# Reordering the sliding-window score matmuls of the prompt attention and narrowing the low-part matmul to half of the contraction rows

A Trainium2 kernel in Tile, reviewed for correctness before it was run.

## The reference

~~~python
import math
import jax, jax.numpy as jnp
from jax import lax
import numpy as np
D_MODEL = 1024
BATCH = 1
SEQ = 4096
DEPTH = 1
DEC_BATCH = 8
DEC_SEQ = 1
PAST_LEN = 4096
PAGE_SIZE = 128
D_MIX = D_MODEL
D_RNN = D_MIX // 2
N_RNN_BLOCKS = 8
RNN_BLOCK = D_RNN // N_RNN_BLOCKS
CONV_W = 4
LRU_C = 8.0
D_ATT = D_MIX - D_RNN
HEAD_DIM = 64
N_HEADS = D_ATT // HEAD_DIM
N_KV_HEADS = 2
GROUP = N_HEADS // N_KV_HEADS
KV_DIM = N_KV_HEADS * HEAD_DIM
WINDOW = 128
N_BUCKETS = 32
MAX_DISTANCE = 128
EPS = 1e-6
NEG_INF = -1e30
SPLITS = (D_RNN, 2 * D_RNN, 2 * D_RNN + D_ATT, 2 * D_RNN + D_ATT + KV_DIM, 2 * D_RNN + D_ATT + 2 * KV_DIM)
D_IN = 2 * D_RNN + 2 * D_ATT + 2 * KV_DIM
kernel_name = 'hymba_rglru_swa_sink_decode_step'
def rms_norm(x, g):
    xf = x.astype(jnp.float32)
    y = xf * lax.rsqrt(jnp.mean(xf * xf, axis=-1, keepdims=True) + EPS)
    return (y * g.astype(jnp.float32)).astype(x.dtype)
def t5_bucket(dist):
    dist = jnp.maximum(dist, 0)
    max_exact = N_BUCKETS // 2
    d = jnp.maximum(dist, 1).astype(jnp.float32)
    large = max_exact + (jnp.log(d / max_exact) / math.log(MAX_DISTANCE / max_exact)
                         * (N_BUCKETS - max_exact)).astype(jnp.int32)
    large = jnp.minimum(large, N_BUCKETS - 1)
    return jnp.where(dist < max_exact, dist, large)
def rel_bias_from_dist(dist, rel_bias):
    b = rel_bias.astype(jnp.float32)[t5_bucket(dist)]
    return jnp.moveaxis(b, -1, 0).reshape(N_KV_HEADS, GROUP, *dist.shape)
def softmax_with_sink(s, sinks):
    sk = jnp.broadcast_to(sinks.astype(jnp.float32).reshape(N_KV_HEADS, GROUP, 1, 1), s.shape[:-1] + (1,))
    p = jax.nn.softmax(jnp.concatenate([s, sk], axis=-1), axis=-1)
    return p[..., :-1]
def window_attention_prompt(q, k, v, sinks, rel_bias):
    B, S = q.shape[:2]
    nb = S // WINDOW
    qb = q.astype(jnp.float32).reshape(B, nb, WINDOW, N_KV_HEADS, GROUP, HEAD_DIM) * (HEAD_DIM ** -0.5)
    pad = jnp.zeros((B, WINDOW, N_KV_HEADS, HEAD_DIM), jnp.float32)
    kp = jnp.concatenate([pad, k.astype(jnp.float32)], axis=1).reshape(B, nb + 1, WINDOW, N_KV_HEADS, HEAD_DIM)
    vp = jnp.concatenate([pad, v.astype(jnp.float32)], axis=1).reshape(B, nb + 1, WINDOW, N_KV_HEADS, HEAD_DIM)
    kb = jnp.concatenate([kp[:, :-1], kp[:, 1:]], axis=2)
    vb = jnp.concatenate([vp[:, :-1], vp[:, 1:]], axis=2)
    qi = jnp.arange(WINDOW)[:, None]
    kj = jnp.arange(2 * WINDOW)[None, :]
    dist = qi + WINDOW - kj
    band = (dist >= 0) & (dist < WINDOW)
    has_prev = (jnp.arange(nb)[:, None, None] > 0) | (kj >= WINDOW)[None]
    mask = band[None] & has_prev
    bias = rel_bias_from_dist(dist, rel_bias)
    s = jnp.einsum('bnqhgd,bnkhd->bnhgqk', qb, kb) + bias[None, None]
    s = jnp.where(mask[None, :, None, None], s, NEG_INF)
    p = softmax_with_sink(s, sinks)
    o = jnp.einsum('bnhgqk,bnkhd->bnqhgd', p, vb)
    return o.reshape(B, S, D_ATT)
def window_attention_sample(q, k, v, k_buf, v_buf, sinks, rel_bias):
    B, T = q.shape[:2]
    wb = k_buf.shape[1]
    kc = jnp.concatenate([k_buf.astype(k.dtype), k], axis=1)
    vc = jnp.concatenate([v_buf.astype(v.dtype), v], axis=1)
    qf = q.astype(jnp.float32).reshape(B, T, N_KV_HEADS, GROUP, HEAD_DIM) * (HEAD_DIM ** -0.5)
    qi = jnp.arange(T)[:, None]
    kj = jnp.arange(wb + T)[None, :]
    dist = qi + wb - kj
    mask = (dist >= 0) & (dist < WINDOW)
    bias = rel_bias_from_dist(dist, rel_bias)
    s = jnp.einsum('bqhgd,bkhd->bhgqk', qf, kc.astype(jnp.float32)) + bias[None]
    s = jnp.where(mask[None, None, None], s, NEG_INF)
    p = softmax_with_sink(s, sinks)
    o = jnp.einsum('bhgqk,bkhd->bqhgd', p, vc.astype(jnp.float32))
    return o.reshape(B, T, D_ATT), kc[:, T:], vc[:, T:]
def causal_conv(x, conv_state, w, b):
    T = x.shape[1]
    xp = jnp.concatenate([conv_state.astype(x.dtype), x], axis=1)
    y = b.astype(x.dtype) + w[0].astype(x.dtype) * xp[:, 0:T]
    for tap in range(1, CONV_W):
        y = y + w[tap].astype(x.dtype) * xp[:, tap:tap + T]
    return y, xp[:, T:]
def rg_lru(x, h0, w_a, b_a, w_x, b_x, lam):
    B, T, _ = x.shape
    xf = x.astype(jnp.float32)
    xb = xf.reshape(B, T, N_RNN_BLOCKS, RNN_BLOCK)
    r = jax.nn.sigmoid(jnp.einsum('btni,nij->btnj', xb, w_a.astype(jnp.float32)).reshape(B, T, D_RNN)
                       + b_a.astype(jnp.float32))
    i = jax.nn.sigmoid(jnp.einsum('btni,nij->btnj', xb, w_x.astype(jnp.float32)).reshape(B, T, D_RNN)
                       + b_x.astype(jnp.float32))
    log_a = -LRU_C * r * jax.nn.softplus(-lam.astype(jnp.float32))
    a = jnp.exp(log_a)
    bx = jnp.sqrt(-jnp.expm1(2.0 * log_a)) * (i * xf)
    def combine(left, right):
        a1, b1 = left
        a2, b2 = right
        return a1 * a2, a2 * b1 + b2
    a_cum, b_cum = lax.associative_scan(combine, (a, bx), axis=1)
    h = a_cum * h0.astype(jnp.float32)[:, None] + b_cum
    return h, h[:, -1]
def decoder_layer(x, conv_state, h0, k_buf, v_buf, win_buf, rel_bias,
                  norm_pre, norm_post, w_in, conv_w, conv_b, w_gate_a, b_gate_a,
                  w_gate_x, b_gate_x, lru_lambda, attn_sinks, w_out):
    B, T, _ = x.shape
    xn = rms_norm(x, norm_pre)
    proj = jnp.einsum('btd,de->bte', xn, w_in.astype(xn.dtype))
    x_rnn, g_rnn, q, k, v, g_att = jnp.split(proj, SPLITS, axis=-1)
    xc, new_conv = causal_conv(x_rnn, conv_state, conv_w, conv_b)
    h, h_last = rg_lru(xc, h0, w_gate_a, b_gate_a, w_gate_x, b_gate_x, lru_lambda)
    rnn_out = h * jax.nn.silu(g_rnn.astype(jnp.float32))
    q = q.reshape(B, T, N_HEADS, HEAD_DIM)
    k = k.reshape(B, T, N_KV_HEADS, HEAD_DIM)
    v = v.reshape(B, T, N_KV_HEADS, HEAD_DIM)
    if k_buf is None:
        att = window_attention_prompt(q, k, v, attn_sinks, rel_bias)
        new_k, new_v = k[:, T - win_buf:], v[:, T - win_buf:]
    else:
        att, new_k, new_v = window_attention_sample(q, k, v, k_buf, v_buf, attn_sinks, rel_bias)
    att_out = att * jax.nn.silu(g_att.astype(jnp.float32))
    mix = jnp.concatenate([rnn_out, att_out], axis=-1).astype(x.dtype)
    out = jnp.einsum('bte,ed->btd', mix, w_out.astype(x.dtype))
    y = x + rms_norm(out, norm_post)
    return y, new_conv, h_last, new_k, new_v
def setup_inputs(seed: int = 0) -> dict:
    key = jax.random.key(seed)
    ks = jax.random.split(key, 20)
    win_buf = min(WINDOW, PAST_LEN)
    nrm = jax.random.normal
    x_prompt = nrm(ks[0], (BATCH, SEQ, D_MODEL), jnp.float32)
    x_sample = nrm(ks[1], (DEC_BATCH, DEC_SEQ, D_MODEL), jnp.float32)
    state_conv = nrm(ks[2], (DEPTH, DEC_BATCH, CONV_W - 1, D_RNN), jnp.float32)
    state_rnn = 0.5 * nrm(ks[3], (DEPTH, DEC_BATCH, D_RNN), jnp.float32)
    cache_k_win = nrm(ks[4], (DEPTH, DEC_BATCH, win_buf, N_KV_HEADS, HEAD_DIM), jnp.float32)
    cache_v_win = nrm(ks[5], (DEPTH, DEC_BATCH, win_buf, N_KV_HEADS, HEAD_DIM), jnp.float32)
    norm_pre = 1.0 + 0.05 * nrm(ks[6], (DEPTH, D_MODEL), jnp.float32)
    norm_post = 1.0 + 0.05 * nrm(ks[7], (DEPTH, D_MODEL), jnp.float32)
    w_in = nrm(ks[8], (DEPTH, D_MODEL, D_IN), jnp.float32) * D_MODEL ** -0.5
    conv_w = nrm(ks[9], (DEPTH, CONV_W, D_RNN), jnp.float32) * CONV_W ** -0.5
    conv_b = 0.01 * nrm(ks[10], (DEPTH, D_RNN), jnp.float32)
    w_gate_a = nrm(ks[11], (DEPTH, N_RNN_BLOCKS, RNN_BLOCK, RNN_BLOCK), jnp.float32) * RNN_BLOCK ** -0.5
    b_gate_a = 0.01 * nrm(ks[12], (DEPTH, D_RNN), jnp.float32)
    w_gate_x = nrm(ks[13], (DEPTH, N_RNN_BLOCKS, RNN_BLOCK, RNN_BLOCK), jnp.float32) * RNN_BLOCK ** -0.5
    b_gate_x = 0.01 * nrm(ks[14], (DEPTH, D_RNN), jnp.float32)
    a0 = jax.random.uniform(ks[15], (DEPTH, D_RNN), jnp.float32, minval=0.9, maxval=0.999)
    s = a0 ** (1.0 / LRU_C)
    lru_lambda = jnp.log(s) - jnp.log1p(-s)
    attn_sinks = 0.5 * nrm(ks[16], (DEPTH, N_HEADS), jnp.float32)
    rel_bias = 0.1 * nrm(ks[17], (N_BUCKETS, N_HEADS), jnp.float32)
    w_out = nrm(ks[18], (DEPTH, D_MIX, D_MODEL), jnp.float32) * D_MIX ** -0.5
    return {'x_prompt': x_prompt, 'x_sample': x_sample, 'state_conv': state_conv, 'state_rnn': state_rnn,
            'cache_k_win': cache_k_win, 'cache_v_win': cache_v_win,
            'norm_pre': norm_pre, 'norm_post': norm_post, 'w_in': w_in, 'conv_w': conv_w, 'conv_b': conv_b,
            'w_gate_a': w_gate_a, 'b_gate_a': b_gate_a, 'w_gate_x': w_gate_x, 'b_gate_x': b_gate_x,
            'lru_lambda': lru_lambda, 'attn_sinks': attn_sinks, 'rel_bias': rel_bias, 'w_out': w_out}
def reference(x_prompt, x_sample, state_conv, state_rnn, cache_k_win, cache_v_win,
              norm_pre, norm_post, w_in, conv_w, conv_b, w_gate_a, b_gate_a, w_gate_x, b_gate_x,
              lru_lambda, attn_sinks, rel_bias, w_out):
    win_buf = cache_k_win.shape[2]
    y_prompt, y_sample = x_prompt, x_sample
    conv_p, rnn_p, kw_p, vw_p = [], [], [], []
    conv_s, rnn_s, kw_s, vw_s = [], [], [], []
    for l in range(DEPTH):
        lw = (norm_pre[l], norm_post[l], w_in[l], conv_w[l], conv_b[l], w_gate_a[l], b_gate_a[l],
              w_gate_x[l], b_gate_x[l], lru_lambda[l], attn_sinks[l], w_out[l])
        zc = jnp.zeros((y_prompt.shape[0], CONV_W - 1, D_RNN), y_prompt.dtype)
        zh = jnp.zeros((y_prompt.shape[0], D_RNN), jnp.float32)
        y_prompt, c, h, kw, vw = decoder_layer(y_prompt, zc, zh, None, None, win_buf, rel_bias, *lw)
        conv_p.append(c)
        rnn_p.append(h)
        kw_p.append(kw)
        vw_p.append(vw)
        y_sample, c, h, kw, vw = decoder_layer(y_sample, state_conv[l], state_rnn[l], cache_k_win[l],
                                               cache_v_win[l], win_buf, rel_bias, *lw)
        conv_s.append(c)
        rnn_s.append(h)
        kw_s.append(kw)
        vw_s.append(vw)
    new_conv_prompt = jnp.stack(conv_p)
    new_rnn_prompt = jnp.stack(rnn_p)
    new_k_win_prompt = jnp.stack(kw_p)
    new_v_win_prompt = jnp.stack(vw_p)
    new_conv_sample = jnp.stack(conv_s)
    new_rnn_sample = jnp.stack(rnn_s)
    new_k_win_sample = jnp.stack(kw_s)
    new_v_win_sample = jnp.stack(vw_s)
    return (y_prompt, y_sample, new_conv_prompt, new_rnn_prompt, new_k_win_prompt, new_v_win_prompt,
            new_conv_sample, new_rnn_sample, new_k_win_sample, new_v_win_sample)
_drawn_inputs = setup_inputs
def setup_inputs(seed=0):
    import zlib
    import numpy as np
    out = dict(_drawn_inputs(seed))
    spreads = {}
    factors = {'b_gate_a': 8.0, 'b_gate_x': 8.0, 'attn_sinks': 8.0, 'rel_bias': 3.755}
    for name, (base, spread) in spreads.items():
        noise = np.random.default_rng([zlib.crc32(name.encode()), seed]).standard_normal(out[name].shape)
        drawn = base * np.exp(spread * noise) if base else spread * noise
        out[name] = __import__('jax').numpy.asarray(drawn.astype(out[name].dtype))
    for name, factor in factors.items():
        out[name] = (out[name] * factor).astype(out[name].dtype)
    return out
~~~

## The kernel before

This version passed the check below.

Parts that the change does not touch are left out, as marked.

~~~python
import math
from contextlib import ExitStack
import concourse.bass as bass
import concourse.tile as tile
from concourse import mybir
from concourse.masks import make_identity
from concourse._compat import with_exitstack
F32 = mybir.dt.float32
F32R = mybir.dt.float32r
U8 = mybir.dt.uint8
AF = mybir.ActivationFunctionType
ALU = mybir.AluOpType
P = 128
D = 1024
KD = D // P
DR = 512
HD = 64
NH = 8
EPS = 1e-6
BIG = 1e30
NSAMP = 8
SEQ = 4096
STEP = 384
A_ORDER = "P1 L P0 P2 R1 X0 R0 P3 X1 R2 X2 R3 S X3".split()
B_FIRST = "V Q0 K Q1 U00 U01 Q2 Q3 G0 U02 U10 G1 U11 U12 M00 M01 G2 G3 M02 X M10 M11 M12".split()
B_ORDER = "Q0 Q1 K Q2 V U00 U01 Q3 U02 U10 G0 U11 G2 G1 M00 M01 M02 U12 G3 M10 M11 M12 X".split()
# ... lines 27 to 31 left out
def hymba_kernel(ctx: ExitStack, tc: tile.TileContext, ins, outs):
# ... lines 33 to 43 left out
    NCH = len(chunks)
    act = nc.scalar.activation
    const = ctx.enter_context(tc.tile_pool(name="const", bufs=1))
    wpool = ctx.enter_context(tc.tile_pool(name="wpool", bufs=8))
    xpool = ctx.enter_context(tc.tile_pool(name="xpool", bufs=12))
    stage = ctx.enter_context(tc.tile_pool(name="stage", bufs=2))
    dram = ctx.enter_context(tc.tile_pool(name="dram", bufs=1, space=bass.MemoryType.DRAM))
    pcms = [tc.tile_pool(name=n, bufs=1, space=bass.MemoryType.PSUM) for n in ("psa0", "psa1", "psa2")]
    ps = [c.__enter__() for c in pcms]
    def ps_mm(n):
        if phase[0] == "A":
            return ps[0].tile([P, 512], F32, tag="mm", name=n, bufs=4)
        return ps[2].tile([P, 512], F32, tag="mm", name=n, bufs=2)
    def ps_s(n):
        if phase[0] == "A":
            return ps[1].tile([P, 1024], F32, tag="s", name=n, bufs=1)
        return ps[0].tile([P, 1024], F32, tag="s", name=n, bufs=2)
    def ps_t(n):
        if phase[0] == "A":
            return ps[2].tile([P, 512], F32, tag="t", name=n, bufs=2)
        return ps[1].tile([P, 512], F32, tag="t", name=n, bufs=1)
    def ps_v(n):
        if phase[0] == "A":
            return ps_t(n)
        return ps[1].tile([P, 512], F32, tag="v", name=n, bufs=1)
    phase = ["A"]
    xT_d = [dram.tile([P, 2, KD, n + s], F32, name=f"xT_d{i}") for i, (_, n, s) in enumerate(chunks)]
    mix_d = [dram.tile([P, KD, n + s], F32, name=f"mix_d{i}") for i, (_, n, s) in enumerate(chunks)]
    rb_d = dram.tile([NH, 256], F32, name="rb_d")
    ident = const.tile([P, P], F32, name="ident")
    make_identity(nc, ident)
    def load_w(src, n, pool, bufs=None, spare=None, eng=nc.vector, fast=False):
        ws = (spare or stage).tile([P, KD, P], F32, tag="ws", name=f"ws_{n}")
        nc.sync.dma_start(ws, src)
        wh = pool.tile([P, KD, P], F32R, tag="wh", name=f"wh_{n}", bufs=bufs)
        wl = pool.tile([P, KD, P], F32R, tag="wl", name=f"wl_{n}", bufs=bufs)
        if fast:
            nc.vector.tensor_copy(wh, ws)
        else:
            act(wh, ws, AF.Copy)
        eng.tensor_sub(wl, ws, wh)
        return wh, wl
    def load_w_in(m, pool=None, bufs=None, spare=None, eng=nc.vector, fast=False):
        return load_w(w_in_v[:, :, m * P:(m + 1) * P], f"in{m}", pool or wpool, bufs, spare, eng, fast)
    def load_w_out(e):
        return load_w(w_out_v[:, e, :].rearrange("p (k c) -> p k c", c=P), f"out{e}", wpool, eng=nc.gpsimd)
    def mm3(out, wh, wl, xh, xl, first, last):
        nc.tensor.matmul(out, wh, xh, start=first, stop=False)
        nc.tensor.matmul(out, wh, xl, start=False, stop=False)
        nc.tensor.matmul(out, wl, xh, start=False, stop=last)
    def project(w, xs, W, n):
        pm = ps_mm(n)
# ... lines 96 to 98 left out
    mhalf = const.tile([P, 1], F32, name="mhalf")
# ... lines 100 to 103 left out
    def root(pool, ss, rows, n):
        rs = pool.tile([P, 1], F32, tag="rs", name=f"rs_{n}", bufs=4)
        nc.gpsimd.tensor_tensor(rs[:rows], ss[:rows], mhalf[:rows], op=ALU.pow)
        return rs
    def load_A(pool, ci):
# ... lines 109 to 113 left out
        for j, (src, rows, off) in enumerate(tiles):
            xs = pool.tile([P, D], F32, tag="xs", name=f"xs_{ci}_{j}", bufs=4)
            nc.sync.dma_start(xs[:rows], src)
            ss = pool.tile([P, 1], F32, tag="ss", name=f"ss_{ci}_{j}", bufs=4)
            if ci == 0 and j == 1:
                sq = pal.tile([P, D], F32, tag="uu", name=f"sq_{ci}_{j}", bufs=1)
                nc.vector.tensor_tensor_reduce(sq[:rows], xs[:rows], xs[:rows], op0=ALU.mult, op1=ALU.add,
                                               scale=1.0 / D, scalar=0.0, accum_out=ss[:rows])
            else:
                sq = pool.tile([P, D], mybir.dt.bfloat16, tag="sq", name=f"sq_{ci}_{j}", bufs=1)
                act(sq[:rows], xs[:rows], AF.Square, scale=1.0 / 32.0, accum_out=ss[:rows])
            rs = rstd(pool, ss, rows, f"{ci}_{j}")
            if ci == 0:
                nc.vector.tensor_scalar(xs[:rows], xs[:rows], rs[:rows], None, op0=ALU.mult)
            else:
                nc.gpsimd.tensor_scalar(xs[:rows], xs[:rows], rs[:rows], 1.0, op0=ALU.mult, op1=ALU.mult)
            xn.append((xs, rows, off))
        return xn
    def prep_A(ci, xn, ks, out):
        t0, npt, ns = chunks[ci]
        W = npt + ns
        for k in ks:
            pt = (ps_t if k % 2 else ps_v)(f"pt_{ci}_{k}")
            for xs, rows, off in xn:
                nc.tensor.transpose(pt[:, off:off + rows], xs[:rows, k * P:(k + 1) * P], ident[:rows, :rows])
            h = xpool.tile([P, STEP], F32R, tag="xh", name=f"xh_{ci}_{k}")[:, :W]
            l = xpool.tile([P, STEP], F32R, tag="xl", name=f"xl_{ci}_{k}")[:, :W]
# ... lines 141 to 145 left out
    def split_x(src, W, n, on_act=False, half=False):
        h = xpool.tile([P, STEP], F32R, tag="xh", name=f"xh_{n}")
        l = xpool.tile([P, STEP], F32R, tag="xl", name=f"xl_{n}")
        if on_act:
            act(h[:, :W], src, AF.Copy, scale=0.5 if half else 1.0)
        else:
            nc.vector.tensor_copy(h[:, :W], src)
        if half:
            nc.vector.scalar_tensor_tensor(l[:, :W], src, 0.5, h[:, :W], op0=ALU.mult, op1=ALU.subtract)
        else:
            nc.vector.tensor_sub(l[:, :W], src, h[:, :W])
        return h[:, :W], l[:, :W]
    cms = [tc.tile_pool(name=n, bufs=1) for n in ("pa_late", "pa", "prep")]
    pal, pa, prep = [c.__enter__() for c in cms]
    xn = load_A(prep, 0)
    def project2(w1, w2, xs, W, n, wait=False):
        p1, p2 = ps_mm(n + "_1"), ps_mm(n + "_2")
        if wait:
            for low in (False, True):
                for k in range(KD):
                    for pm, w in ((p1, w1), (p2, w2)):
                        if low:
                            nc.tensor.matmul(pm[:, :W], w[1][:, k, :], xs[0][k], start=False, stop=k == KD - 1)
                        else:
                            nc.tensor.matmul(pm[:, :W], w[0][:, k, :], xs[0][k], start=k == 0, stop=False)
                            nc.tensor.matmul(pm[:, :W], w[0][:, k, :], xs[1][k], start=False, stop=False)
            return p1, p2
        for k in range(KD):
# ... lines 174 to 176 left out
    grow = stage.tile([KD, P], F32, tag="xf", name="grow", bufs=4)
# ... lines 178 to 180 left out
    gpre = const.tile([P, KD], F32, name="gpre")
    nc.vector.tensor_copy(gpre, cp0[:, 0:KD])
    AORDER = [m for item in A_ORDER if item[0] == "P" for m in (int(item[1]), 4 + int(item[1]))]
    wA = {m: load_w_in(m, eng=nc.gpsimd, fast=True) for m in AORDER[:2]}
    xA = ([], [])
    prep_A(0, xn, range(KD), xA)
    crow = stage.tile([32, P], F32, tag="xf", name="crow", bufs=4)
# ... lines 188 to 194 left out
    cT = const.tile([P, 32], F32, name="cT")
# ... lines 196 to 199 left out
    hba = const.tile([P, 4], F32, name="hba")
    hbx = const.tile([P, 4], F32, name="hbx")
    nc.vector.tensor_scalar(hba, cT[:, 20:24], 0.5, None, op0=ALU.mult)
    nc.vector.tensor_scalar(hbx, cT[:, 24:28], 0.5, None, op0=ALU.mult)
    sp2 = const.tile([P, 4], F32, name="sp2")
    sp4n = const.tile([P, 4], F32, name="sp4n")
    spt = prep.tile([P, 20, 4], F32, name="spt")
# ... lines 207 to 236 left out
    xrprev = [None] * 4
    lo, hi = slice(0, HD), slice(HD, P)
    def proj_A(pool, ci, c, ws, xs):
        t0, npt, ns = chunks[ci]
        W = npt + ns
        pm, pmg = project2(ws[c], ws[4 + c], xs, W, f"pr_{ci}_{c}", ci == 0 and c == AORDER[0])
        xr = pool.tile([P, STEP + 4], F32, tag="xr", name=f"xr_{ci}_{c}", bufs=3)
        if ci:
            nc.gpsimd.tensor_copy(xr[:, 0:3], xrprev[c])
        else:
            nc.gpsimd.memset(xr[:, 0:3], 0.0)
        act(xr[:, 3:3 + W], pm[:, :W], AF.Copy)
        xrprev[c] = const.tile([P, 3], F32, tag=f"xh{c}", name=f"xh_{ci}_{c}", bufs=2)
        nc.gpsimd.tensor_copy(xrprev[c], xr[:, npt:npt + 3])
        xc = pal.tile([P, STEP], F32, tag="xc", name=f"xc_{ci}_{c}", bufs=3)
# ... lines 252 to 260 left out
        xk = pool.tile([P, 2, STEP], F32R, tag="xk", name=f"xk_{ci}_{c}", bufs=2)
# ... lines 262 to 264 left out
        th = pool.tile([P, STEP], F32, tag="thg", name=f"thg_{ci}_{c}", bufs=3)
        act(th[:, :W], pm[:, :W], AF.Tanh, scale=0.5)
        sg = pal.tile([P, STEP], F32, tag="sg", name=f"sg_{ci}_{c}", bufs=5)
        nc.vector.scalar_tensor_tensor(sg[:, :W], th[:, :W], 1.0, pm[:, :W], op0=ALU.add, op1=ALU.mult)
        return xc, xk, sg
    def rnn_A(pool, ci, c, uu, xc, xk, sg):
        t0, npt, ns = chunks[ci]
        W = npt + ns
        pg = ps_s(f"gt_{ci}_{c}")
        for g in range(2):
            o = pg[:, g * 512:g * 512 + W]
            mm3(o, gwh[:, 2 * c + g, :], gwl[:, 2 * c + g, :], xk[:, 0, :W], xk[:, 1, :W], True, True)
        def wt(tag, bufs=2, pool=pool):
            return pool.tile([P, STEP], F32, tag=tag, name=f"{tag}_{ci}_{c}", bufs=bufs)[:, :W]
# ... lines 279 to 289 left out
    def scan_A(pool, ci, uu, parts):
        t0, npt, ns = chunks[ci]
        W = npt + ns
        act(uu[:, :, :W], uu[:, :, :W], AF.Sqrt, scale=-0.25)
        for c, (aa, ix, sg) in enumerate(parts):
            nc.gpsimd.tensor_mul(ix, ix, uu[:, c, :W])
            hh = pal.tile([P, STEP], F32, tag="hh", name=f"hh_{ci}_{c}", bufs=4)
            nc.vector.tensor_tensor_scan(hh[:, :npt], aa[:, :npt], ix[:, :npt], hprev[c] if ci else 0.0,
                                         op0=ALU.mult, op1=ALU.add)
            hprev[c] = const.tile([P, 1], F32, tag=f"hl{c}", name=f"hl_{ci}_{c}", bufs=2)
# ... lines 300 to 307 left out
    xrs = const.tile([P, 4, NSAMP], F32, name="xrs")
    hs = const.tile([P, 4, NSAMP], F32, name="hs")
    scT = const.tile([P, 4, 3, NSAMP], F32, name="scT")
    h0T = const.tile([P, 4, NSAMP], F32, name="h0T")
    qz = const.tile([P, NSAMP, NH], F32, name="qz")
    ksT = const.tile([P, NSAMP], F32, name="ksT")
    vsT = const.tile([P, NSAMP], F32, name="vsT")
    sgS = const.tile([P, 4, NSAMP], F32, name="sgS")
    bneg = const.tile([P, NH, 130], F32, name="bneg")
    msk = const.tile([P, P], U8, name="msk")
    big = const.tile([P, 1], F32, name="big")
    bs = const.tile([NH, P], F32, name="bs")
    sk8 = const.tile([NH, 1], F32, name="sk8")
    def setup_bias(pool):
        oh = pool.tile([32, 256], F32, tag="misc", name="oh", bufs=1)
        nc.sync.dma_start(oh, onehot)
        rb = pool.tile([32, NH], F32, name="rb")
        nc.sync.dma_start(rb, rel_bias)
        nc.sync.dma_start(sk8, sinks.rearrange("o h -> h o"))
        pr = ps_t("pr_bias")
        nc.tensor.matmul(pr[:NH, 0:256], rb, oh, start=True, stop=True)
        rn = pool.tile([NH, 256], F32, tag="misc", name="rn", bufs=1)
        nc.vector.tensor_scalar(rn, pr[:NH, 0:256], -1.0, None, op0=ALU.mult)
# ... lines 331 to 333 left out
        rev = stage.tile([P, NH, P], F32, tag="ws", name="rev")
        nc.sync.dma_start(rev, bass.AP(tensor=r0.tensor, offset=r0.offset, ap=[[1, P], [256, NH], [1, P]]))
        anti = pool.tile([P, P], F32, tag="misc", name="anti", bufs=1)
# ... lines 337 to 339 left out
        for half in range(2):
            pr2 = ps_t(f"pr_rev{half}")
            nc.tensor.matmul(pr2, anti, rev[:, 4 * half:4 * half + 4, :].rearrange("p h k -> p (h k)"),
                             start=True, stop=True)
            nc.vector.tensor_copy(bneg[:, 4 * half:4 * half + 4, 0:P], pr2.rearrange("p (h k) -> p h k", k=P))
        skb = pool.tile([P, NH], F32, name="skb")
        nc.sync.dma_start(skb, sinks.broadcast_to([P, NH]))
        nc.vector.tensor_scalar(bneg[:, :, P:P + 1], skb.rearrange("p (h o) -> p h o", o=1), -1.0, None, op0=ALU.mult)
        upper = pool.tile([P, P], F32, tag="misc", name="upper", bufs=1)
# ... lines 349 to 355 left out
    gwh = pa.tile([P, 8, P], F32R, name="gwh")
    gwl = pa.tile([P, 8, P], F32R, name="gwl")
    for i, m in enumerate(AORDER[2:], 2):
        wA[m] = load_w_in(m, spare=prep if i % 3 == 2 else None)
    gwf = pal.tile([P, 8, P], F32, tag="uu", name="gwf", bufs=1)
    nc.gpsimd.memset(gwf, 0.0)
    for g, w in enumerate((w_ga, w_gx)):
        wv = w[0].rearrange("(c two) i j -> two i c j", two=2)
        for par, r in enumerate((lo, hi)):
            nc.sync.dma_start(gwf[r, g::2, r], wv[par])
    act(gwh, gwf, AF.Copy)
    nc.vector.tensor_sub(gwl, gwf, gwh)
    scr = pa.tile([32, DR], F32, tag="misc", name="scr", bufs=1)
# ... lines 369 to 376 left out
    nc.vector.tensor_copy(h0T, spv[:, :, 24:32])
    st = [{} for _ in chunks]
    st[0]["x"] = xA
    for ci in range(NCH):
        for item in A_ORDER:
            f, s = item[0], st[ci]
            c = int(item[1:] or 0)
            if f == "P":
                s["p", c] = proj_A(pa, ci, c, wA, s["x"])
            elif f == "R":
                if "uu" not in s:
                    s["uu"] = pal.tile([P, 4, STEP], F32, tag="uu", name=f"uu_{ci}", bufs=1)
# ... lines 389 to 391 left out
            elif ci + 1 < NCH:
                if f == "L":
                    s["n"] = load_A(prep, ci + 1)
                else:
                    x = st[ci + 1].setdefault("x", ([], []))
                    prep_A(ci + 1, s["n"], (2 * c, 2 * c + 1), x)
        if ci == 9:
# ... lines 399 to 401 left out
    def put_rows(views, rows, dst, n):
# ... lines 403 to 405 left out
        sb = stage.tile([P, 512], F32, tag="ws", name=f"rows_{n}")
        nc.vector.tensor_copy(sb[:rows], pt[:rows])
        nc.sync.dma_start(dst, sb[:rows])
    def put_states():
        put_rows([xrprev[c] for c in range(4)], 3, o_convp[0, 0], "convp")
        put_rows([hprev[c] for c in range(4)], 1, o_rnnp[0], "rnnp")
        put_rows([xrs[:, c] for c in range(4)], NSAMP, o_convs[0, :, 2, :], "convs")
        put_rows([hs[:, c] for c in range(4)], NSAMP, o_rnns[0], "rnns")
        nc.sync.dma_start(o_convs[0, :, 0:2, :], st_conv[0, :, 1:3, :])
    def split_k(src, W, out, kv):
        r = slice(kv * HD, (kv + 1) * HD)
        for d in (lo, hi):
            act(out[d, kv, 0, P:P + W], src[r, :W], AF.Copy, scale=-0.125)
        for d in (lo, hi):
            nc.vector.scalar_tensor_tensor(out[d, kv, 1, P:P + W], src[r, :W], -0.125, out[r, kv, 0, P:P + W],
                                           op0=ALU.mult, op1=ALU.subtract)
    def load_x(ci):
        t0, npt, ns = chunks[ci]
        W = npt + ns
        out = ([], [])
        for k in range(KD):
            for i, tag in enumerate(("xh", "xl")):
                t = xpool.tile([P, STEP], F32R, tag=tag, name=f"{tag}_B{ci}_{k}")[:, :W]
                nc.sync.dma_start(t.bitcast(F32), xT_d[ci][:, i, k, :])
                out[i].append(t)
        return out
    def prep_B(ci, src, on_act, half=()):
        t0, npt, ns = chunks[ci]
        W = npt + ns
        xh, xl = [], []
        for k in range(KD):
            xf = stage.tile([P, STEP], F32, tag="xf", name=f"xf_{src.name}_{k}", bufs=4)
            nc.sync.dma_start(xf[:, :W], src[:, k, :])
            h, l = split_x(xf[:, :W], W, f"{src.name}_{k}", on_act, k in half)
            xh.append(h)
            xl.append(l)
        return xh, xl
    kprev = [None, None]
    def chunk_B(ci, st, before):
        t0, npt, ns = chunks[ci]
        W = npt + ns
        nb = npt // P
        last = ci == NCH - 1
        def key():
            kt = pb.tile([P, 2, 2, P + STEP], F32R, tag="kt", name=f"kt_{ci}", bufs=2)
            if ci:
                pk, pn = kprev
                nc.vector.tensor_copy(kt[:, :, :, 0:P], pk[:, :, :, pn:pn + P])
            kprev[:] = [kt, npt]
            st["kt"] = kt
            pm = project(wB[12], st["xs"], W, f"pk_{ci}")
            for kv in range(2):
                split_k(pm, npt, kt, kv)
            if ns:
                nc.vector.tensor_copy(ksT, pm[:, npt:W])
            if last:
                kl = pbl.tile([P, 2 * P], F32, tag="sh", name="kl", bufs=2)[:, :P]
                act(kl, pm[:, npt - P:npt], AF.Copy)
                pt = ps_t("pt_kl")
                nc.tensor.transpose(pt[:, 0:P], kl, ident)
                kr = pbl.tile([P, 2 * P], F32, tag="sh", name="kr", bufs=2)[:, :P]
                nc.vector.tensor_copy(kr, pt[:, 0:P])
                nc.sync.dma_start(o_kp.rearrange("o b j v d -> (o b j) (v d)"), kr)
        def value():
            pm = project(wB[13], st["xs"], W, f"pv_{ci}")
            vt = pb1.tile([P, STEP], F32, tag="vt", name=f"vt_{ci}", bufs=1)
            act(vt[:, :W], pm[:, :W], AF.Copy)
            if ns:
                nc.vector.tensor_copy(vsT, vt[:, npt:W])
            pv = ps_v(f"pvt_{ci}")
            for b in range(nb):
                nc.tensor.transpose(pv[:, b * P:(b + 1) * P], vt[:, b * P:(b + 1) * P], ident)
            st["vs"] = vs = [pb.tile([P, 2, 2, HD], F32R, tag="vs", name=f"vs_{ci}_{b}", bufs=6) for b in range(nb)]
            pvv = pv[:, 0:nb * P].rearrange("p (b v d) -> p b v d", v=2, d=HD)
            for b in range(nb):
                act(vs[b][:, :, 0, :], pvv[:, b], AF.Copy, scale=0.5)
                nc.vector.scalar_tensor_tensor(vs[b][:, :, 1, :], pvv[:, b], 0.5, vs[b][:, :, 0, :],
                                               op0=ALU.mult, op1=ALU.subtract)
            if last:
                vr = pbl.tile([P, 2 * P], F32, tag="sh", name="vr", bufs=2)[:, :P]
                act(vr, pv[:, (nb - 1) * P:nb * P], AF.Copy)
                nc.sync.dma_start(o_vp.rearrange("o b j v d -> (o b j) (v d)"), vr)
        def query(c):
            pm = project(wB[8 + c], st["xs"], W, f"pq_{ci}_{c}")
            sq = pb1.tile([P, 2, STEP], F32R, tag="sq", name=f"sq_{ci}_{c}", bufs=4)
            act(sq[lo, 0, :npt], pm[lo, :npt], AF.Copy)
            act(sq[hi, 1, :npt], pm[hi, :npt], AF.Copy)
            nc.vector.tensor_sub(sq[hi, 0, :npt], pm[lo, :npt], sq[lo, 0, :npt])
            nc.vector.tensor_sub(sq[lo, 1, :npt], pm[hi, :npt], sq[hi, 1, :npt])
            if ns:
                kv = c // 2
                for par in range(2):
                    act(qz[kv * HD:(kv + 1) * HD, :, 2 * c + par], pm[par * HD:(par + 1) * HD, npt:W], AF.Copy,
                        scale=0.125)
            st["q", c] = sq
        def gate(c):
            pm = project(wB[14 + c], st["xs"], W, f"pga_{ci}_{c}")
            th = pbl.tile([P, STEP], F32, tag="thb", name=f"thb_{ci}_{c}", bufs=1)
            act(th[:, :W], pm[:, :W], AF.Tanh, scale=0.5)
            if c % 2 == 0:
                st["sg", c // 2] = pbl.tile([P, 2, STEP], F32, tag="sgb", name=f"sgb_{ci}_{c}", bufs=3)
            sg = st["sg", c // 2]
            nc.vector.scalar_tensor_tensor(sg[:, c % 2, :W], th[:, :W], 1.0, pm[:, :W], op0=ALU.add, op1=ALU.mult)
            if ns:
                nc.vector.tensor_copy(sgS[:, c], sg[:, c % 2, npt:W])
        def unit(kv, b):
            if b >= nb:
                return
            if b == 0:
                st["mx", kv] = pbl.tile([P, 2, STEP], F32, tag="mxb", name=f"mxb_{ci}_{kv}", bufs=2)
            kt, vs, mx = st["kt"], st["vs"], st["mx", kv]
            vprev = before["vs"][-1] if ci else None
            n = f"{ci}_{kv}_{b}"
            first = ci == 0 and b == 0
            S = ps_s(f"S_{n}").rearrange("p (h k) -> p h k", h=4)
            kr = slice(P, 2 * P) if first else slice(b * P, b * P + 2 * P)
            for g in range(4):
                c, par = kv * 2 + g // 2, g % 2
                o = S[:, g, P:2 * P] if first else S[:, g, :]
                qa = st["q", c][:, par, b * P:(b + 1) * P]
                nc.tensor.matmul(o, qa, kt[:, kv, 0, kr], start=True, stop=False)
                nc.tensor.matmul(o, qa, kt[:, kv, 1, kr], start=False, stop=True)
            if not first:
                vp = vs[b - 1][:, kv] if b else vprev[:, kv]
                vx = pbl.tile([P, 3, 2, HD], F32R, tag="vx", name=f"vx_{n}", bufs=2)
                act(vx[lo, 0], vs[b][lo, kv], AF.Copy)
                act(vx[hi, 0], vp[hi], AF.Copy)
                for r in (lo, hi):
                    act(vx[r, 1], vp[lo], AF.Copy)
                    act(vx[r, 2], vp[hi], AF.Copy)
            tt = pb.tile([P, 4, 130], F32, tag="tt", name=f"tt_{n}", bufs=3)
            nc.gpsimd.tensor_copy(tt[:, :, P:P + 1], bneg[:, 4 * kv:4 * kv + 4, P:P + 1])
            own = S[:, :, P:2 * P]
            mb = msk.rearrange("p (o k) -> p o k", o=1).broadcast_to([P, 4, P])
            if first:
                dat = big.rearrange("p (o k) -> p o k", o=1).broadcast_to([P, 4, P])
            else:
                dat = S[:, :, 0:P]
            nc.vector.copy_predicated(own, mb, dat)
            nm = pb.tile([P, 4], F32, tag="nm", name=f"nm_{n}", bufs=4)
            for g in range(4):
                nc.vector.tensor_tensor_reduce(tt[:, g, 0:P], own[:, g, :], bneg[:, kv * 4 + g, 0:P], op0=ALU.add,
                                               op1=ALU.min, scale=1.0, scalar=3.0e38, accum_out=nm[:, g:g + 1])
            nc.vector.tensor_tensor(nm, nm, bneg[:, 4 * kv:4 * kv + 4, P], op=ALU.min)
            sm = pb.tile([P, 4], F32, tag="sm", name=f"sm_{n}", bufs=4)
            for g in range(4):
                act(tt[:, g, 0:P + 1], tt[:, g, 0:P + 1], AF.Exp, scale=-1.0, bias=nm[:, g:g + 1],
                    accum_out=sm[:, g:g + 1])
            ri = pb.tile([P, 4], F32, tag="ri", name=f"ri_{n}", bufs=4)
            nc.vector.reciprocal(ri, sm)
            pp = tt[:, :, 0:P]
            nc.vector.tensor_mul(pp, pp, ri.rearrange("p (h o) -> p h o", o=1).broadcast_to([P, 4, P]))
            pt = ps_t(f"pT_{n}")
            for g in range(4):
                nc.tensor.transpose(pt[:, g * P:(g + 1) * P], pp[:, g, :], ident)
            ph = pbl.tile([P, 4, P], F32R, tag="ph", name=f"ph_{n}", bufs=2)
            pl = pbl.tile([P, 4, P], F32R, tag="pl", name=f"pl_{n}", bufs=1)
            phs, pls = ph.rearrange("p h k -> p (h k)"), pl.rearrange("p h k -> p (h k)")
            act(phs, pt, AF.Copy)
            nc.vector.tensor_sub(pls, pt, phs)
            po = ps_v(f"po_{n}")
            if first:
                for i, w in enumerate((ph, pl)):
                    nc.tensor.matmul(po, vs[b][:, kv].rearrange("p l d -> p (l d)"),
                                     w.rearrange("p h k -> p (h k)"), start=i == 0, stop=i == 1)
            else:
                p2 = pbl.tile([P, 4, P], F32R, tag="p2", name=f"p2_{n}", bufs=1)
                for src in (ph, pl):
                    for r, ro in ((lo, hi), (hi, lo)):
                        dst = p2[r if src is ph else ro, :, r]
                        nc.gpsimd.affine_select(dst, src[r, :, r], pattern=[[0, 4], [-1, HD]],
                                                compare_op=ALU.is_gt, fill=0.0, base=0, channel_multiplier=1)
                        nc.gpsimd.affine_select(src[r, :, r], src[r, :, r], pattern=[[0, 4], [1, HD]],
                                                compare_op=ALU.is_ge, fill=0.0, base=0, channel_multiplier=-1)
                pog = po.rearrange("p (h k) -> p h k", k=P)
                for r, vm, v2 in ((lo, vx[:, 0], vx[:, 1]), (hi, vs[b][:, kv], vx[:, 2])):
                    for i, (w, v) in enumerate(((ph, vm), (pl, vm), (p2, v2))):
                        nc.tensor.matmul(pog[:, :, r], v.rearrange("p l d -> p (l d)"), w[:, :, r],
                                         start=i == 0, stop=i == 2)
            pov = po.rearrange("p (c two k) -> p two c k", two=2, k=P)
            sh = pbl.tile([P, 2, P], F32, tag="sh", name=f"sh_{n}", bufs=2)
            act(sh[lo], pov[hi, 0], AF.Copy)
            act(sh[hi], pov[lo, 1], AF.Copy)
            oo = mx[:, :, b * P:(b + 1) * P]
            nc.vector.tensor_add(oo[lo], pov[lo, 0], sh[lo])
            nc.vector.tensor_add(oo[hi], pov[hi, 1], sh[hi])
        def scale(kv, b):
            if b >= nb:
                return
            mx = st["mx", kv]
            oo = mx[:, :, b * P:(b + 1) * P]
            nc.gpsimd.tensor_mul(oo, oo, st["sg", kv][:, :, b * P:(b + 1) * P])
            if b == nb - 1:
                nc.sync.dma_start(mix_d[ci][:, 4 + 2 * kv:6 + 2 * kv, 0:npt], mx[:, :, 0:npt])
        return {"K": key, "V": value, "Q": query, "G": gate, "U": unit, "M": scale}
    def attend_sample(pool):
        def window(new, cache, dst, n):
            pr = ps_t(f"pr_{n}")
            nc.tensor.transpose(pr[:NSAMP, 0:P], new, ident)
            row = pbl.tile([NSAMP, P], F32, tag="sh", name=f"row_{n}", bufs=2)
            nc.vector.tensor_copy(row, pr[:NSAMP, 0:P])
            win = pbl.tile([P, NSAMP, P], F32, tag="wh", name=f"win_{n}", bufs=2)
            nc.sync.dma_start(win[0:P - 1], cache[0].rearrange("b j v d -> j b (v d)")[1:P])
            nc.sync.dma_start(win[P - 1:P], row)
            nc.sync.dma_start(dst[0].rearrange("b j v d -> j b (v d)"), win)
            return win
        kw = window(ksT, ck, o_ks, "k")
        vw = window(vsT, cv, o_vs, "v")
        yield
        kT = pbl.tile([P, NSAMP, P], F32, tag="wl", name="kT_s", bufs=2)
        for half in range(2):
            pt = ps_t(f"ptk_{half}")
            for b in range(4):
                nc.tensor.transpose(pt[:, b * P:(b + 1) * P], kw[:, half * 4 + b, :], ident)
            nc.vector.tensor_copy(kT[:, half * 4:half * 4 + 4].rearrange("p b k -> p (b k)"), pt)
        yield
        T = pbl.tile([P, NSAMP, P], F32, tag="wl", name="T_s", bufs=2)[:NH]
        for half, f in enumerate((ps_t, ps_v)):
            S = f(f"S_samp{half}")[:NH].rearrange("p (b k) -> p b k", k=P)
            for b in range(4):
                nc.tensor.matmul(S[:, b, :], qz[:, half * 4 + b, :], kT[:, half * 4 + b, :], start=True, stop=True)
            nc.vector.tensor_tensor(T[:, half * 4:half * 4 + 4], S,
                                    bs.rearrange("p (o k) -> p o k", o=1).broadcast_to([NH, 4, P]), op=ALU.add)
        m = pool.tile([NH, 4, NSAMP], F32, name="m_s")
        nc.vector.tensor_reduce(m[:, 0], T, axis=mybir.AxisListType.X, op=ALU.max)
        nc.vector.tensor_scalar(m[:, 1], m[:, 0], sk8, None, op0=ALU.max)
        nc.vector.tensor_sub(T, T, m[:, 1].rearrange("p (b o) -> p b o", o=1).broadcast_to([NH, NSAMP, P]))
        act(T, T, AF.Exp)
        nc.vector.tensor_reduce(m[:, 2], T, axis=mybir.AxisListType.X, op=ALU.add)
        act(m[:, 3], m[:, 1], AF.Exp, scale=-1.0, bias=sk8)
        nc.vector.tensor_add(m[:, 2], m[:, 2], m[:, 3])
        nc.vector.reciprocal(m[:, 0], m[:, 2])
# ... lines 638 to 642 left out
        PT = pool.tile([P, NSAMP, NH], F32, name="PT_s")
# ... lines 644 to 646 left out
        for b in range(NSAMP):
            nc.tensor.matmul(po[:, b * NH:(b + 1) * NH], vw[:, b, :], PT[:, b, :], start=True, stop=True)
        pov = po[:, 0:NSAMP * NH].rearrange("p (b c two) -> p two c b", c=4, two=2)
        at = pool.tile([P, 4, NSAMP], F32, name="at_s")
        for par in range(2):
            for kv in range(2):
                act(at[par * HD:(par + 1) * HD, 2 * kv:2 * kv + 2, :],
                    pov[kv * HD:(kv + 1) * HD, par, 2 * kv:2 * kv + 2, :], AF.Copy)
        nc.vector.scalar_tensor_tensor(at, at, 0.5, sgS, op0=ALU.mult, op1=ALU.mult)
        n = chunks[-1][1]
# ... lines 657 to 660 left out
    pcms = [tc.tile_pool(name=n, bufs=1, space=bass.MemoryType.PSUM) for n in ("psb0", "psb1", "psb2")]
    ps[:] = [c.__enter__() for c in pcms]
    cms = [tc.tile_pool(name=n, bufs=1) for n in ("pb_late", "pb", "pb1")]
    pbl, pb, pb1 = [c.__enter__() for c in cms]
    xB = load_x(0)
    for item in B_FIRST:
        if item[0] in "KVQG":
            m = {"K": 12, "V": 13, "Q": 8, "G": 14}[item[0]] + (int(item[1]) if item[0] in "QG" else 0)
            wB[m] = load_w_in(m, eng=nc.gpsimd) if len(wB) < 8 else load_w_in(m, pbl, 2, eng=nc.gpsimd)
    state = [{} for _ in chunks]
    state[0]["xs"] = xB
    work = [chunk_B(ci, state[ci], state[ci - 1]) for ci in range(NCH)]
    for ci in range(NCH):
        for item in B_ORDER if ci else B_FIRST:
            f, args = item[0], [int(i) for i in item[1:]]
            if f == "X":
                if ci + 1 < NCH:
                    state[ci + 1]["xs"] = load_x(ci + 1)
            else:
                work[ci][f](*args)
        if ci == 1:
            put_states()
    gpost = pb.tile([P, D], F32, tag="kt", name="gpost", bufs=2)
# ... lines 684 to 687 left out
    for ci in range(NCH):
        t0, npt, ns = chunks[ci]
        mh, ml = prep_B(ci, mix_d[ci], True, range(4))
        tiles = [(x_p[t0 + i * P:t0 + (i + 1) * P, :], y_p[t0 + i * P:t0 + (i + 1) * P, :], P, i * P)
                 for i in range(npt // P)]
        if ns:
            both = pbl.tile([P, 8, 40], F32R, tag="thb", name="both", bufs=1)
            zero = pbl.tile([P, 8, 24], F32, tag="sh", name="zero", bufs=2)
# ... lines 696 to 701 left out
        for j, (xsrc, ydst, rows, off) in enumerate(tiles):
            n = f"{ci}_{j}"
            final = ci == NCH - 1 and j == len(tiles) - 1
            xr = stage.tile([P, D], F32, tag="ws", name=f"xr2_{n}")[:rows]
            nc.sync.dma_start(xr, xsrc)
            if final:
                cuts = [(0, 512), (512, 768), (768, D)]
                po = [f(f"out_{n}_{i}") for i, f in enumerate((ps_mm, ps_t, ps_v))]
            else:
                cuts = [(0, 512), (512, D)]
                if turn % 3 == 0:
                    po = [ps_mm(f"out_{n}_{i}") for i in range(2)]
                else:
                    po = ps_s(f"out_{n}")
                    po = [po[:, 0:512], po[:, 512:D]]
                turn += 1
            po = [p[:, 0:c[1] - c[0]] for p, c in zip(po, cuts)]
            ss = const.tile([P, 3], F32, tag="ssc", name=f"ssc_{n}", bufs=4)
            def product(e, p, c):
                wh, wl = [w.rearrange("p k c -> p (k c)")[:, c[0]:c[1]] for w in wC[e]]
                st, sp = e == 0, e == 7
                if rows < P:
                    nc.tensor.matmul(p[:40], both[:, e, :], wh, start=st, stop=False)
                    nc.tensor.matmul(p[:40], both[:, e, :], wl, start=False, stop=sp)
                    return
                a, b = mh[e][:, off:off + rows], ml[e][:, off:off + rows]
                nc.tensor.matmul(p, a, wh, start=st, stop=False)
                nc.tensor.matmul(p, a, wl, start=False, stop=False)
                nc.tensor.matmul(p, b, wh, start=False, stop=sp)
            if final:
                for p, c in zip(po, cuts):
                    for e in range(8):
                        product(e, p, c)
            else:
                for e in range(8):
                    for p, c in zip(po, cuts):
                        product(e, p, c)
            if rows < P:
                for i, p in enumerate(po):
                    low = pbl.tile([NSAMP, 512], F32, tag="sgb", name=f"low_{i}", bufs=3)
                    act(low, p[32:40], AF.Copy)
                    nc.vector.tensor_add(p[:rows], p[:rows], low)
            for i, (p, c) in enumerate(zip(po, cuts)):
                sq = stage.tile([P, 512], mybir.dt.bfloat16, tag="sqc", name=f"sqc_{n}_{i}", bufs=1)
                act(sq[:rows, :c[1] - c[0]], p[:rows], AF.Square, scale=1.0 / 32.0, accum_out=ss[:rows, i:i + 1])
                if final and i:
                    po[i] = stage.tile([P, STEP], F32, tag="xf", name=f"pg_{i}", bufs=4)[:, 0:c[1] - c[0]]
# ... lines 749 to 753 left out
            for p, c in zip(po, cuts):
                o = xr[:, c[0]:c[1]]
                nc.vector.scalar_tensor_tensor(o, p[:rows], rs[:rows], o, op0=ALU.mult, op1=ALU.add)
                if final:
                    nc.sync.dma_start(ydst[:, c[0]:c[1]], o)
            if not final:
                nc.sync.dma_start(ydst, xr)
        if ci:
# ... lines 762 to 766 left out
_INS = ['x_prompt', 'x_sample', 'state_conv', 'state_rnn', 'cache_k_win', 'cache_v_win', 'norm_pre', 'norm_post',
        'w_in', 'conv_w', 'conv_b', 'w_gate_a', 'b_gate_a', 'w_gate_x', 'b_gate_x', 'lru_lambda', 'attn_sinks',
        'rel_bias', 'w_out']
_OUTS = [((1, 4096, 1024), 'float32'), ((8, 1, 1024), 'float32'), ((1, 1, 3, 512), 'float32'), ((1, 1, 512), 'float32'),
# ... lines 771 to 780 left out
def build(nc, arrays):
    args = []
    for name in _INS + ['onehot']:
        a = arrays[f"in_{name}_dram"]
        args.append(nc.dram_tensor(f"in_{name}_dram", a.shape, mybir.dt.from_np(a.dtype), kind="ExternalInput").ap())
    res = []
    for i, (shape, dtype) in enumerate(_OUTS):
        res.append(nc.dram_tensor(f"out_{i}_dram", shape, F32, kind="ExternalOutput").ap())
    with tile.TileContext(nc, schedule_with_timeline_sim=True) as tc:
        hymba_kernel(tc, args, res)
def kernel(**inputs):
    import numpy as np
    import concourse.bacc as bacc
    from concourse.bass_utils import run_bass_kernel_spmd
    nc = bacc.Bacc("TRN2", target_bir_lowering=False, num_devices=1, dynamic_dma_scratch_size=1024)
    arrays = {f"in_{name}_dram": np.ascontiguousarray(inputs[name]) for name in _INS}
    arrays["in_onehot_dram"] = _bucket_table()
# ... lines 798 to 801 left out
~~~

## The change

The change shortens the score stage of `unit` on TensorE. The full-height products against the high part of the keys are issued first for all four heads, alternating between the two banks of `S`. The corrections against the low part of the keys follow, each on only the 64 partitions that hold the high part of the query, so that successive corrections use opposite halves of the array and can overlap. The negligible low-times-low product is dropped.

~~~diff
--- before.py
+++ after.py
@@ -518,14 +518,16 @@
             n = f"{ci}_{kv}_{b}"
             first = ci == 0 and b == 0
             S = ps_s(f"S_{n}").rearrange("p (h k) -> p h k", h=4)
             kr = slice(P, 2 * P) if first else slice(b * P, b * P + 2 * P)
-            for g in range(4):
+            def score(g, low):
                 c, par = kv * 2 + g // 2, g % 2
-                o = S[:, g, P:2 * P] if first else S[:, g, :]
-                qa = st["q", c][:, par, b * P:(b + 1) * P]
-                nc.tensor.matmul(o, qa, kt[:, kv, 0, kr], start=True, stop=False)
-                nc.tensor.matmul(o, qa, kt[:, kv, 1, kr], start=False, stop=True)
+                r = ((lo, hi)[par]) if low else slice(0, P)
+                nc.tensor.matmul(S[:, g, P:2 * P] if first else S[:, g, :],
+                                 st["q", c][r, par, b * P:(b + 1) * P], kt[r, kv, int(low), kr],
+                                 start=not low, stop=low, skip_group_check=True)
+            for g, low in ((0, False), (2, False), (1, False), (3, False), (0, True), (3, True), (2, True), (1, True)):
+                score(g, low)
             if not first:
                 vp = vs[b - 1][:, kv] if b else vprev[:, kv]
                 vx = pbl.tile([P, 3, 2, HD], F32R, tag="vx", name=f"vx_{n}", bufs=2)
                 act(vx[lo, 0], vs[b][lo, kv], AF.Copy)
~~~

## The check

The check is the build for the chip, then a run in the instruction-level simulator with its race detector on. The run must end, and the outputs must be finite and agree with the reference within bounds. The ways it can end:

A. it passes
B. a data race: two accesses to the same memory (SBUF, PSUM or DRAM) that nothing orders, a PSUM bank conflict among them
C. a semaphore race: a wait that different increments can meet, or an increment or clear that is not ordered with a wait and can change what the wait sees
D. deadlock or hang: instructions wait on each other for ever, whether the build finds the cycle, the simulator stops, or the run times out
E. NaN or inf turns up in an output or on the way
F. wrong values: finite, but they differ from the reference by more than the check allows
G. a read of memory that was never written or still holds another tile's data, or an access out of bounds
H. the build refuses the kernel: no space, an operand or instruction that the hardware rules do not allow, or a check of the builder such as low-precision accumulation
I. the chip stops the program with an error

## The review, before the run

**Operands of the narrowed matmul.** `query` puts the high part of an even head in `sq[lo, 0]` and its residue in `sq[hi, 0]`. An odd head has its high part in `sq[hi, 1]` and its residue in `sq[lo, 1]`. `split_k` writes the high and low key parts to both halves. The full-height matmul against `kt[:, kv, 0]` therefore gives qh·kh + ql·kh. The narrowed one, with `r = ((lo, hi)[par])`, gives qh·kl. Only ql·kl is lost, which is negligible. This is safe.

**Shapes and partitions.** Both operands of the narrowed matmul start at partition 0 or 64 and span 64 rows, which are legal row-tile positions. The output is 128 partitions by 256 columns, or 128 columns when `first`, inside one bank. The columns `kr` of `kt` are written by `split_k` or by the copy from `pk`. Nothing unwritten is read.

**Cross-engine order.** `copy_predicated` and `tensor_tensor_reduce` read `S` after all eight matmuls, and Tile tracks those dependencies. The `S` slots stay at `bufs=2`, and no new tile or semaphore appears, so deadlock and space look unchanged.

**Accumulation state, the place that deserves the least trust.** `S` is `[P, 1024]` fp32, which is 4 KiB per partition, or two banks. Each head takes 256 columns. Heads 0 and 1 share the first bank, and heads 2 and 3 share the second.

The Trainium skill's "PSUM — Partial Sum Buffer" page says that a matmul with the start flag clears the written-bits of the whole 2 KiB bank on the quadrants it writes. The data stays. A later matmul without the flag overwrites wherever the bit is clear.

The old loop closed each head before opening the next, so the clear did no harm. The new code keeps `start=not low` on every head and issues `(0, False), (2, False), (1, False), (3, False)` before any low pass.

Tracing bank 0:
- `score(0, False)` clears the bank, writes columns 0–255 and sets their bits.
- `score(1, False)` clears the bank again, including head 0's bits, then sets bits on columns 256–511 only.
- `score(0, True)` has `start=False` and finds clear bits on columns 0–255. It overwrites head 0's main product with qh·kl.
- `score(1, True)` finds its bits set and adds correctly.

Bank 1 behaves the same way: head 2 is overwritten and head 3 is right. With `first` only the column width changes, and the result is the same.

Two of the four heads in every `(kv, b)` unit therefore keep only the rounding correction, a number near zero. Their softmax is driven by bias, mask and sink alone. The reference scores have a spread of order one, so `mix` and then `y_prompt` are clearly off. All values stay finite, because the exponent still subtracts the correct extreme of what it sees. The sample path and the state outputs do not use this `S`.

`skip_group_check=True` removes the group check's objection to two open groups in one bank, so that check is not expected to stop this. It does not change the bits. Setting `start` only on heads 0 and 2 would work, since heads 1 and 3 would then find clear bits and overwrite. Finishing one head per bank before opening the next would also work.

**Row tiles in one bank.** `(3, True)` on the high rows is followed by `(2, True)` on the low rows, both in bank 1. On silicon, different row tiles may not write one bank at the same time, so a short overlap there is a second hazard. These are accesses of one engine issued in order, so the race detector probably does not report it.

**Chances.** A 0.11, B 0.05, C 0.01, D 0.01, E 0.01, F 0.75, G 0.01, H 0.04, I 0.01.

Forecast: F

## The result

The version failed with a data race.

~~~text
PsumBankConflict: PSUM bank conflict (core 0): PE WRITE(S_0_0_0_5844) and the earlier PE WRITE(S_0_0_0_5844) both use PSUM bank 1, partitions 0-31, and nothing orders them: the earlier instruction is PE instruction #2760 and engine PE is only synchronized with PE instructions through #2748. PSUM collision: two Tensor Engine matmuls from different row tiles (stationary operands at SBUF partitions 64 and 0, tiling mode 64x128) write the same PSUM bank quadrant (partitions 0-127 and 0-127) without ordering. The PE array runs different row tiles of one tiling mode concurrently; on trn2 this is NRT error 1004 (PSUM_COLLISION) at 4 or more fp32 columns per matmul and silently wrong sums at 1-2 columns. Order the two with a semaphore wait, or put them on different banks. (neuron-cc's scheduler fences such pairs, in a pass concourse does not run; Tile serializes the accesses to each PSUM bank.)
Prior Instruction I-5850 :  PE Matmult out=[dt.float32@S_0_0_0_5844_set+896:[[1024, 128], [1, 128]]] in=[dt.float32r@kt_0_5779_set+131712:[[2048, 64], [1, 128]], dt.float32r@sq_0_1_5838_set+49536:[[768, 64], [1, 128]]] start_tensor_calc=False stop_tensor_calc=True tile_size=(64, 128) tile_position=(64, 0) 
Current Instruction I-5851 :  PE Matmult out=[dt.float32@S_0_0_0_5844_set+640:[[1024, 128], [1, 128]]] in=[dt.float32r@kt_0_5779_set+640:[[2048, 64], [1, 128]], dt.float32r@sq_0_1_5838_set:[[768, 64], [1, 128]]] start_tensor_calc=False stop_tensor_calc=True tile_size=(64, 128) tile_position=(0, 0) 
~~~

## The repair

A later version passed the same check. Against the failing version:

~~~diff
--- before.py
+++ after.py
@@ -516,23 +516,26 @@
             kt, vs, mx = st["kt"], st["vs"], st["mx", kv]
             vprev = before["vs"][-1] if ci else None
             n = f"{ci}_{kv}_{b}"
             first = ci == 0 and b == 0
             S = ps_s(f"S_{n}").rearrange("p (h k) -> p h k", h=4)
             kr = slice(P, 2 * P) if first else slice(b * P, b * P + 2 * P)
             def score(g, low):
                 c, par = kv * 2 + g // 2, g % 2
                 r = ((lo, hi)[par]) if low else slice(0, P)
-                nc.tensor.matmul(S[:, g, P:2 * P] if first else S[:, g, :],
+                slot = slots[g]
+                nc.tensor.matmul(S[:, slot, P:2 * P] if first else S[:, slot, :],
                                  st["q", c][r, par, b * P:(b + 1) * P], kt[r, kv, int(low), kr],
-                                 start=not low, stop=low, skip_group_check=True)
-            for g, low in ((0, False), (2, False), (1, False), (3, False), (0, True), (3, True), (2, True), (1, True)):
-                score(g, low)
+                                 start=not low and g < 2, stop=low, skip_group_check=True)
+            slots = (0, 2, 1, 3)
+            for low in (False, True):
+                for g in range(4):
+                    score(g, low)
             if not first:
                 vp = vs[b - 1][:, kv] if b else vprev[:, kv]
                 vx = pbl.tile([P, 3, 2, HD], F32R, tag="vx", name=f"vx_{n}", bufs=2)
                 act(vx[lo, 0], vs[b][lo, kv], AF.Copy)
                 act(vx[hi, 0], vp[hi], AF.Copy)
                 for r in (lo, hi):
                     act(vx[r, 1], vp[lo], AF.Copy)
                     act(vx[r, 2], vp[hi], AF.Copy)
             tt = pb.tile([P, 4, 130], F32, tag="tt", name=f"tt_{n}", bufs=3)
@@ -540,19 +543,19 @@
             own = S[:, :, P:2 * P]
             mb = msk.rearrange("p (o k) -> p o k", o=1).broadcast_to([P, 4, P])
             if first:
                 dat = big.rearrange("p (o k) -> p o k", o=1).broadcast_to([P, 4, P])
             else:
                 dat = S[:, :, 0:P]
             nc.vector.copy_predicated(own, mb, dat)
             nm = pb.tile([P, 4], F32, tag="nm", name=f"nm_{n}", bufs=4)
             for g in range(4):
-                nc.vector.tensor_tensor_reduce(tt[:, g, 0:P], own[:, g, :], bneg[:, kv * 4 + g, 0:P], op0=ALU.add,
+                nc.vector.tensor_tensor_reduce(tt[:, g, 0:P], own[:, slots[g], :], bneg[:, kv * 4 + g, 0:P], op0=ALU.add,
                                                op1=ALU.min, scale=1.0, scalar=3.0e38, accum_out=nm[:, g:g + 1])
             nc.vector.tensor_tensor(nm, nm, bneg[:, 4 * kv:4 * kv + 4, P], op=ALU.min)
             sm = pb.tile([P, 4], F32, tag="sm", name=f"sm_{n}", bufs=4)
             for g in range(4):
                 act(tt[:, g, 0:P + 1], tt[:, g, 0:P + 1], AF.Exp, scale=-1.0, bias=nm[:, g:g + 1],
                     accum_out=sm[:, g:g + 1])
             ri = pb.tile([P, 4], F32, tag="ri", name=f"ri_{n}", bufs=4)
             nc.vector.reciprocal(ri, sm)
             pp = tt[:, :, 0:P]
~~~

## Which parts matter

Each of these was run through the same check:

- only the part of the repair at lines 525 to 529 (from `nc.tensor.matmul(S[:, g, P:2 * P] if first else S[:, g, :],`) of the failing version: gave wrong values ("output 0 (1, 4096, 1024): relative error 1.229e-01 (under 2e-2 is asked for); farthest at (0, 8, 178): -1.3192270994186401 for 1.0764163732528687 / output 1 (8, 1, 1024): relative error 7.132e-07 (under 2e-2 is asked for); farthest at (3, 0, 957): -0.3509330749511719 for -0.3509378433227539 / output 2 (1, 1, 3, 512): relative error 6.188e-07 (under 2e-2 is asked for); farthest at (0, 0, 2, 69): 0.7068694233894348 for 0.7068729996681213")

## Why

**The fault.** The narrowed matmuls use only half the contraction rows, through `r = ((lo, hi)[par]) if low else slice(0, P)`. Even heads take SBUF partitions 0–63 and odd heads take 64–127. These are two different row tiles of the PE array in one tiling mode. The output place stayed `S[:, g, ...]`, so heads 0 and 1 share one PSUM bank of `S` and heads 2 and 3 share the other. Each bank is therefore written by both row tiles.

**How the message arises.** The low pass runs in the order `(0, True), (3, True), (2, True), (1, True)`.

| Call | Row tile | Bank of `S` |
|---|---|---|
| `score(0, True)` | 0 | first |
| `score(3, True)` | 64 | second |
| `score(2, True)` | 0 | second |
| `score(1, True)` | 64 | first |

The second and third calls are neighbours on different row tiles in the same bank. The tool names exactly these two.

- I-5850 writes at offset 896 = 3·256 + 128, which is head 3 in the `first` form. Its `tile_position` is (64, 0).
- I-5851 writes at offset 640 = 2·256 + 128, which is head 2. Its `tile_position` is (0, 0).
- Both offsets exceed 512 fp32, so both fall in the second bank of `S`. Tile `S_0_0_0` is chunk 0, `kv` 0, block 0.

No line puts a wait between the two matmuls. PE is synchronised only through #2748 and the earlier matmul is #2760, so the checker counts them as concurrent. The old loop used all 128 rows in every matmul and had no row tiles to collide.

**What the repair does.** `slots = (0, 2, 1, 3)` places heads 0 and 2 (both `lo`) in the first bank and heads 1 and 3 (both `hi`) in the second. Each bank now receives narrowed matmuls from one row tile only. That removes the collision itself and does not hide it from the check.

The run of lines 525 to 529 alone, which carries the new slots, the new `start` and the new loop order together, agrees with this: the race was gone and wrong values came instead. Output 0 was off by 1.229e-01. That part moved heads 1 and 2 to each other's slots, while the reduction still read `own[:, g, :]`. Head 1 was thus paired with head 2's scores, and the reverse. The second hunk, `own[:, slots[g], :]`, completes the relocation. It does not act on the race.

**Other lines of the first hunk.** `start=not low and g < 2` has nothing to do with the collision. It mends a second fault. Under `start=not low`, the start of the second head in a bank clears the written-bits of the first head. That head's low product then overwrites its main product, by the rule in the Trainium skill's "PSUM — Partial Sum Buffer" page. In the repair, heads 2 and 3 find clear bits and overwrite, and the low pass adds.

The new loop order is not needed against the collision. With the new slots, the old order also keeps one row tile per bank (not run).

**Not settled.** No run changed `slots` while keeping `start=not low`, so the second fault was not seen separately. The run stopped at the first conflict, so it does not show whether heads 0 and 1, with two matmuls between them, would also have been reported. The message says that Tile serializes accesses to each bank. Nothing shown explains why this pair went unordered.

## On a chip

Yes, by the evidence shown. The Trainium skill's "PSUM — Partial Sum Buffer" page says that two TensorE writes from different row tiles of one tiling mode into one bank and quadrant raise error 1004 at 4 or more fp32 columns. These matmuls write 128 or 256 columns, and the tool message says the same. The kernel itself was run only in the simulator.

## The review in hindsight

The review found the exact pair: "`(3, True)` on the high rows is followed by `(2, True)` on the low rows, both in bank 1." It then set the pair aside: "These are accesses of one engine issued in order, so the race detector probably does not report it." That step assumed that the race detector takes issue order on one engine as ordering, though the review itself had named the hazard on silicon. The PSUM rules make different row tiles the exception, and the check's own wording for B includes a PSUM bank conflict. B got 0.05 for that reason.

With the pair counted, the order in which the faults show would have pointed to B rather than F. The collision arises in the first unit of chunk 0, whereas values are compared only once the run has ended.

The accumulation trace is sound by the written-bits rule, and the repair changes `start` in the way the review's reasoning calls for. Its suggestion of "Setting `start` only on heads 0 and 2" would still have left the colliding pair in place (not run). The four-row table of head, row tile and bank would have shown both that and the remedy of regrouping heads by parity.

## What to carry to other kernels

When a matmul is narrowed to part of the contraction rows, list for each one its row tile and its PSUM bank, and either keep different row tiles of one tiling mode on different banks or order their writes to the same bank and quadrant with a wait or an explicit drain. Issue order on TensorE is not enough between different row tiles of one tiling mode that write the same bank and quadrant. When outputs are moved to other slots for this, move every reader's index too: the partial repair without that gave wrong values. When two groups on disjoint columns are open in the same bank and the same quadrants, put the start flag only on the first matmul issued there.
